# A change to a kernel

A Trainium2 kernel in Tile for eight cores. Each change is traced through the code before it is run; then its result is given, and at the end why.

## The inputs

From the reference program:

~~~python
D_MODEL = 1024
BATCH = 1
SEQ = 256
DEPTH = 2
CHUNK = 64
Q_BLOCK = 128
HEAD_DIM = 64
FOX_HEADS = 6
SB_HEADS = 6
FOX_WIDTH = FOX_HEADS * HEAD_DIM
SB_WIDTH = SB_HEADS * HEAD_DIM
MIX_WIDTH = D_MODEL
SSM_WIDTH = MIX_WIDTH - FOX_WIDTH - SB_WIDTH
SSM_GROUP = 16
SSM_GROUPS = SSM_WIDTH // SSM_GROUP
SSM_STATE = 64
D_FF = 3584
N_EXPERTS = 8
TOP_K = 2
N_DENSE_LAYERS = (DEPTH + 1) // 2
N_MOE_LAYERS = DEPTH // 2
EPS = 1e-6
PROJ_SIZES = (
    FOX_WIDTH, FOX_WIDTH, FOX_WIDTH, FOX_HEADS,
    SB_WIDTH, SB_WIDTH, SB_WIDTH,
    SSM_WIDTH,
)
PROJ_WIDTH = sum(PROJ_SIZES)
PROJ_SPLITS = [int(v) for v in np.cumsum(PROJ_SIZES)[:-1]]
kernel_name = "hybrid_fox_stickbreak_s5_moe_trunk"
~~~

## The kernel

This version passes the check below.

~~~python
import numpy as np
import ml_dtypes
from concourse import mybir
import concourse.bass as bass
BF = mybir.dt.bfloat16
F32 = mybir.dt.float32
HF = mybir.dt.float16
I32 = mybir.dt.int32
ACT = mybir.ActivationFunctionType
ALU = mybir.AluOpType
AX = mybir.AxisListType
G8 = [list(range(8))]
AXES = ("core_a", "core_b", "hbm")
NEG = -1.0e30
EPS = 1e-6
CAP = 128
NA, NB = 10, 3
BUD0 = (5.2, 6.0)
BUD1 = (5.2, 7.0)
BUD_FFN = 15.0
BUD_A2A = 4.4
BUD_H1 = 9.5
BUD_MOE = 3.2
PRE, PRE_C = 3, 88
TIERS = (56, 64, 72, 80, 88, 96, 104, 112, 120, 128)
ARM_ENGINES = [mybir.EngineType.PE, mybir.EngineType.Activation, mybir.EngineType.DVE, mybir.EngineType.SP]
SET6 = "natural_log_exp_and_others"
PI2 = 6.283185307179586
def input_shard_spec():
    return {
        "x": (None, AXES, None),
        "dense_w_gate": (None, None, AXES),
        "dense_w_up": (None, None, AXES),
        "dense_w_down": (None, AXES, None),
        "ssm_a_re": (None, AXES, None),
        "ssm_a_im": (None, AXES, None),
        "ssm_log_dt": (None, AXES),
        "ssm_b_re": (None, AXES, None, None),
        "ssm_b_im": (None, AXES, None, None),
        "ssm_c_re": (None, AXES, None, None),
        "ssm_c_im": (None, AXES, None, None),
        "ssm_d": (None, AXES),
        "moe_w_gate": (None, AXES, None, None),
        "moe_w_up": (None, AXES, None, None),
        "moe_w_down": (None, AXES, None, None),
    }
def _consts():
    p = np.arange(128)[:, None]
    f = np.arange(128)[None, :]
    one = np.ones((128, 128))
    parts = {
        "ident": (p == f) * 1.0,
        "meanD": one / 1024.0,
        "tri": (p <= f) * 1.0,
        "ones": one,
        "ntri": (p >= f) * -8.0,
        "nones": one * -8.0,
        "maskF": np.where(f <= p, 0.0, NEG),
        "maskS": np.where(p < f, 0.0, NEG),
        "blk64": (p // 64 == f // 64) / 64.0,
        "blk16": (p // 16 == f // 16) / 16.0,
        "stri": (p < f) * 1.0,
        "sumT": ((f < 64) & (f // 32 == (f % 32) // 16) & (f % 16 == p % 16)) * 1.0,
        "cmask": ((p // 64 == f // 16) & (f < 32)) * 1.0,
    }
    names = list(parts)
    cb = np.concatenate([parts[n] for n in names], axis=1).astype(ml_dtypes.bfloat16)
    return names, cb
def kernel(tc, ins, outs):
    nc = tc.nc
    GP, SY = nc.gpsimd, nc.sync
    info_ns = mybir.DependencyInfo(mybir.DependencyClass.NoSync, mybir.DependencyReason.DATA)
    info_sync = mybir.DependencyInfo(mybir.DependencyClass.Sync, mybir.DependencyReason.DATA)
    in_order = [False]
    def order(later, earlier):
        tc.add_manual_dep(later.ins, earlier.ins.name, info_ns, reason="order")
        return later
    class InOrder:
        def __init__(self, engine):
            self.engine, self.last = engine, None
        def __getattr__(self, name):
            f = getattr(self.engine, name)
            def call(*args, **kw):
                op = f(*args, **kw)
                if in_order[0]:
                    if self.last is not None:
                        order(op, self.last)
                    self.last = op
                return op
            return call
    V, S, PE = InOrder(nc.vector), InOrder(nc.scalar), InOrder(nc.tensor)
    def keep_order(on):
        in_order[0] = on
        for e in (V, S, PE):
            e.last = None
    pid = SY.partition_id()
    vpid = nc.vector.partition_id()
    S.preload_act_table_set(SET6)
    def tt(out, a, b, op, eng=None):
        return (eng or V).tensor_tensor(out, a, b, op)
    def ts(out, a, s1, s2, op0, op1=None, eng=None):
        if op1 is None:
            return (eng or V).tensor_scalar(out, a, s1, None, op0)
        return (eng or V).tensor_scalar(out, a, s1, s2, op0, op1)
    def stt(out, a, s, b, op0, op1):
        return V.scalar_tensor_tensor(out, a, s, b, op0, op1)
    def mm(out, lhsT, rhs, start, stop):
        return PE.matmul(out, lhsT=lhsT, rhs=rhs, start=start, stop=stop, skip_group_check=True)
    def exchange(dst, src, **pat):
        with tc.collective(replica_groups=G8, shared_outs=[dst], sems=1) as cc:
            (recv,) = cc.sems
            inc = cc.remote_dma_broadcast_einops(dst, src, remote_sem=recv, **pat)
            cc.wait_inc(recv, inc, acquire=[dst])
    names, cb_np = _consts()
    cb_d = nc.inline_tensor(cb_np, name="cb_d")
    eye_d = nc.inline_tensor(np.eye(8, dtype=np.float32), name="eye_d")
    cpool_cm = tc.sbuf_pool(name="cpool", bufs=1)
    cp = cpool_cm.__enter__()
    wpool_cm = tc.sbuf_pool(name="wpool", bufs=1)
    wp = wpool_cm.__enter__()
    mpool_cm = tc.sbuf_pool(name="mpool", bufs=1)
    mp = mpool_cm.__enter__()
    ps_cm = tc.psum_pool(name="ps", bufs=1)
    ps = ps_cm.__enter__()
    def bank(i, shape, dt, name):
        return ps.tile(shape, dt, tag=f"b{i}", name=name)
    x_loc = cp.tile([32, 1024], BF, name="x_loc")
    S.dma_start(out=x_loc[:], in_=ins["x"][0])
    rowA = cp.tile([16, 128], BF, name="rowA")
    rowS = cp.tile([6, 128], BF, name="rowS")
    rowC = cp.tile([6, 128], BF, name="rowC")
    rowB = cp.tile([24, 128], BF, name="rowB")
    cb = cp.tile([128, 128 * len(names)], BF, name="cb")
    S.dma_start(out=cb[:, 0:256], in_=cb_d[:, 0:256])
    S.dma_start(out=rowA[:], in_=ins["attn_norm"].rearrange("l (k p) -> (l k) p", p=128))
    V.memset(rowC[:], 0.0)
    id16 = cp.tile([128, 128], HF, name="id16")
    GP.tensor_copy(id16[:], cb[:, 0:128])
    K = {n: cb[:, i * 128:(i + 1) * 128] for i, n in enumerate(names)}
    triones = cb[:, names.index("tri") * 128:(names.index("tri") + 2) * 128]
    iof = cp.tile([128, 256], F32, name="iof")
    GP.iota(iof[:], [[1, 256]], base=0, channel_multiplier=0, allow_small_or_imprecise_dtypes=True)
    onehot = cp.tile([128, 8], F32, name="onehot")
    one32 = cp.tile([33, 1], F32, name="one32")
    V.memset(one32[:], 1.0)
    epsc = cp.tile([128, 1], F32, name="epsc")
    V.memset(epsc[:], EPS)
    epsb = cp.tile([128, 1], F32, name="epsb")
    V.memset(epsb[0:64], 0.0)
    V.memset(epsb[64:128], EPS)
    NCH = 7
    def chunk_src(kind, c):
        if kind == "d":
            return ins["moe_w_down"][0, 0].rearrange("(b p) d -> p b d", p=128)[:, c * 4:(c + 1) * 4, :]
        w = ins["moe_w_gate" if kind == "g" else "moe_w_up"]
        return w[0, 0].rearrange("(k p) f -> p k f", p=128)[:, :, c * 512:(c + 1) * 512]
    def chunk_tile(pool, kind, c, tag=None):
        shape = [128, 4, 1024] if kind == "d" else [128, 8, 512]
        return pool.tile(shape, BF, name=f"ch_{kind}{c}", tag=tag or f"ch_{kind}{c}")
    chunks = {}
    corder = []
    for c in range(NCH):
        corder += [("g", c), ("u", c)]
    corder += [("d", c) for c in range(NCH)]
    gate_on = {}
    hd6 = pid % 6
    l0_cm = tc.tile_pool(name="l0", bufs=1, side="right")
    l0 = l0_cm.__enter__()
    def load_win(l, pool, dma):
        win = pool.tile([128, 8, 417], BF, name=f"win{l}")
        src = ins["w_in"][l].rearrange("(k p) c -> p k c", p=128)
        def uf():
            dma(win[:, :, 384:416], src[:, :, bass.ds(pid * 32 + 2310, 32)])
            dma(win[:, :, 416:417], src[:, :, bass.ds(hd6 + 1152, 1)])
        def qkv(ms=range(3), dma=dma):
            for m in ms:
                for i in range(2):
                    dma(win[:, :, 128 * m + 64 * i:128 * m + 64 * i + 64], src[:, :, bass.ds(hd6 * 64 + (1158 * i + 384 * m), 64)])
        return win, uf, qkv
    def sdma(out, in_):
        SY.dma_start(out=out, in_=in_)
    win0, ld_uf, ld_qkv = load_win(0, l0, sdma)
    sbw = cp.tile([128, 2, 2, 16], BF, name="sbw")
    scw = cp.tile([32, 2, 2, 2, 64], BF, name="scw")
    dsk = cp.tile([32, 2], BF, name="dsk")
    bfor = cp.tile([128, 12], BF, name="bfor")
    wglu_raw = cp.tile([128, 2, 2, 256], BF, name="wglu_raw")
    wglu = cp.tile([128, 2, 2, 256], BF, name="wglu")
    SY.dma_start(out=rowS[0:2, :], in_=ins["ssm_a_re"].rearrange("l g n -> l (g n)"))
    SY.dma_start(out=rowS[2:4, :], in_=ins["ssm_a_im"].rearrange("l g n -> l (g n)"))
    SY.dma_start(out=rowS[4:6, :].rearrange("l (g n) -> l g n", g=2), in_=ins["ssm_log_dt"][:, :].unsqueeze(2).broadcast_to([2, 2, 64]))
    ld_uf()
    ld_qkv([0])
    sdma(sbw[:, :, 0, :], ins["ssm_b_re"].rearrange("l g n c -> (g n) l c"))
    sdma(sbw[:, :, 1, :], ins["ssm_b_im"].rearrange("l g n c -> (g n) l c"))
    def mid_params():
        for i, nm in enumerate(("ssm_c_re", "ssm_c_im")):
            for r in range(2):
                sdma(scw[:, :, i, r, :], ins[nm].rearrange("l g c n -> (g c) l n"))
        sdma(dsk[:], ins["ssm_d"].rearrange("l c -> c l"))
    def first_params():
        sdma(rowC[0:2, 0:64], ins["fox_q_norm"][:, :])
        sdma(rowC[2:4, 0:64], ins["fox_k_norm"][:, :])
        sdma(onehot[:], eye_d[bass.ds(pid, 1), :].broadcast_to([128, 8]))
        sdma(bfor[:], ins["b_forget"].rearrange("l h -> (l h)").unsqueeze(0).broadcast_to([128, 12]))
        sdma(cb[:, 256:], cb_d[:, 256:])
        sdma(rowC[4:6, :].rearrange("l (i d) -> l i d", i=2), ins["out_norm"][:, 0:768].rearrange("l (i c) -> l i c", i=2)[:, :, bass.ds(hd6 * 64, 64)])
    def late_params():
        sdma(rowB[0:16, :], ins["ffn_norm"].rearrange("l (k p) -> (l k) p", p=128))
        for l in range(2):
            sdma(rowB[16 + 2 * l:18 + 2 * l, :].rearrange("j (r c) -> j r c", r=8), ins["out_norm"][l, 768:1024].rearrange("(r j c) -> j r c", j=2, c=16))
            sdma(rowB[20 + 2 * l:22 + 2 * l, :].rearrange("j (r c) -> j r c", r=8), ins["ssm_b_glu"][l].rearrange("(r j c) -> j r c", j=2, c=16))
        for l in range(2):
            for j in range(2):
                sdma(wglu_raw[:, l, j, :], ins["ssm_w_glu"][l].rearrange("(r j c) d -> j r c d", j=2, c=16)[j])
        sdma(wr[:], ins["moe_w_router"][0].rearrange("(k p) e -> p k e", p=128))
    wr = cp.tile([128, 8, 8], BF, name="wr")
    prfA = cp.tile([128, 16], F32, name="prfA")
    prfS = cp.tile([128, 6], F32, name="prfS")
    prfC = cp.tile([128, 6], F32, name="prfC")
    prfB = cp.tile([128, 28], F32, name="prfB")
    dskf = cp.tile([32, 2], F32, name="dskf")
    def turn(row, n, dst):
        pp0 = bank(7, [128, n], BF, "pp0")
        PE.transpose(pp0[:], row[:], K["ident"][0:n, 0:n])
        V.tensor_copy(dst, pp0[:])
    def params_b():
        turn(rowB, 24, prfB[:, 0:24])
        ts(prfB[:, 24:28], prfB[:, 20:24], -1.0, None, ALU.mult)
    def prep_glu():
        for l in range(2):
            GP.tensor_copy(wglu[:, l].rearrange("p j (m s e) -> p j m s e", m=2, s=8), wglu_raw[:, l].rearrange("p j (s m e) -> p j m s e", m=2, s=8))
    sins = []
    scx = cp.tile([128, 20, 2], F32, name="scx")
    tabs = [cp.tile([128, 2, 256], F32, name=f"tab{l}") for l in range(2)]
    MAGIC = 12582912.0
    TWO_PI = 6.2831852
    def frac_s(eng, dst_s, src, scr):
        ts(scr, src, MAGIC, None, ALU.add, eng=eng)
        ts(scr, scr, -MAGIC, None, ALU.add, eng=eng)
        tt(dst_s, src, scr, ALU.subtract, eng)
    def frac_c(eng, dst_c, dst_s, scr):
        ts(dst_c, dst_s, 0.25, None, ALU.add, eng=eng)
        frac_s(eng, dst_c, dst_c, scr)
    def prep_ssm(tpl):
        are, aim, ldt = prfS[:, 0:2], prfS[:, 2:4], prfS[:, 4:6]
        dt, mag, th, r0, scr, cs, sn, den, u1, u2, cre, cim = (scx[:, i, :] for i in range(12))
        fr = scx[:, 12:14, :]
        order(S.activation(dt, ldt, ACT.Exp), last_norm[0])
        order(tt(th, dt, aim, ALU.mult), last_h[0])
        tt(mag, dt, are, ALU.mult)
        S.activation(mag, mag, ACT.Exp)
        ts(r0, th, 1.0 / PI2, None, ALU.mult)
        frac_s(V, fr[:, 1, :], r0, scr)
        frac_c(V, fr[:, 0, :], fr[:, 1, :], scr)
        sins.append(S.activation(scx[:, 14:16, :], fr, ACT.Sin, scale=TWO_PI))
    def prep_tab(l, tpl):
        t1 = tpl.tile([128, 256], F32, name=f"prt{l}", tag="tz")
        t2 = tpl.tile([128, 256], F32, name=f"prs{l}", tag="yr")
        tf = tpl.tile([128, 2, 256], F32, name=f"ptf{l}", tag="m1")
        ts(t1[:], iof[:], scx[:, 13, l:l + 1], None, ALU.mult)
        frac_s(V, tf[:, 1, :], t1[:], t2[:])
        frac_c(V, tf[:, 0, :], tf[:, 1, :], t2[:])
        return S.activation(tabs[l][:], tf[:], ACT.Sin, scale=TWO_PI)
    def prep_coef():
        are, aim = prfS[:, 0:2], prfS[:, 2:4]
        dt, mag, th, r0, scr, cs, sn, den, u1, u2, cre, cim = (scx[:, i, :] for i in range(12))
        tt(den, are, are, ALU.mult)
        tt(u1, aim, aim, ALU.mult)
        tt(den, den, u1, ALU.add)
        V.reciprocal(den, den)
        tt(cs, scx[:, 14, :], mag, ALU.mult)
        tt(sn, scx[:, 15, :], mag, ALU.mult)
        ts(cs, cs, -1.0, None, ALU.add)
        tt(u1, cs, are, ALU.mult)
        tt(u2, sn, aim, ALU.mult)
        tt(u1, u1, u2, ALU.add)
        tt(cre, u1, den, ALU.mult)
        tt(u1, sn, are, ALU.mult)
        tt(u2, cs, aim, ALU.mult)
        tt(u1, u1, u2, ALU.subtract)
        tt(cim, u1, den, ALU.mult)
    def prep_layer(l, apl, tpl):
        P = {}
        P["fn"] = prfB[:, 8 * l:8 * l + 8]
        P["ons"] = prfB[:, 16 + 2 * l:18 + 2 * l]
        P["nbg"] = prfB[:, 24 + 2 * l:26 + 2 * l]
        P["ona"] = prfC[:, 4 + l:5 + l]
        cre, cim = scx[:, 10, l:l + 1], scx[:, 11, l:l + 1]
        P["tab"] = tabs[l]
        P["mag"] = scx[:, 1, l:l + 1]
        rf = apl.tile([128, 2], F32, name=f"rf{l}")
        bs = tpl.tile([128, 8], F32, name="bs")
        P["gqk"], P["bf"] = rf[0:64, 0:1], rf[:, 1:2]
        sb = sbw[:, l]
        bb = tpl.tile([128, 2, 16], F32, name="bb")
        bt = tpl.tile([128, 2, 16], F32, name="bt")
        bw = tpl.tile([128, 2, 32], BF, name="bw")
        bT = apl.tile([32, 2, 128], BF, name=f"bT{l}")
        cT = apl.tile([128, 3, 32], BF, name=f"cT{l}")
        dD = apl.tile([32, 32], BF, name=f"dD{l}")
        def part_b():
            ts(bb[:, 0, :], sb[:, 0, :], cre, None, ALU.mult)
            ts(bt[:, 0, :], sb[:, 1, :], cim, None, ALU.mult)
            ts(bb[:, 1, :], sb[:, 1, :], cre, None, ALU.mult)
            ts(bt[:, 1, :], sb[:, 0, :], cim, None, ALU.mult)
            V.memset(bw[:], 0.0)
            for j in range(2):
                sl = slice(64 * j, 64 * j + 64)
                ch = slice(16 * j, 16 * j + 16)
                tt(bw[sl, 0, ch], bb[sl, 0, :], bt[sl, 0, :], ALU.subtract)
                tt(bw[sl, 1, ch], bb[sl, 1, :], bt[sl, 1, :], ALU.add)
            pb = bank(7, [32, 2, 128], BF, f"pb{l}")
            for i in range(2):
                PE.transpose(pb[:, i, :], bw[:, i, :], K["ident"])
            V.tensor_copy(bT[:], pb[:])
        def part_f():
            stt(rf[0:64, 0:1], prfC[0:64, l:l + 1], 0.125, prfC[0:64, 2 + l:3 + l], ALU.mult, ALU.mult)
            tt(bs[:, 0:6], bfor[:, 6 * l:6 * l + 6], onehot[:, 0:6], ALU.mult)
            V.tensor_reduce(rf[:, 1:2], bs[:, 0:6], AX.X, ALU.add)
        def part_c():
            pc = bank(7, [128, 2, 32], BF, f"pc{l}")
            for i in range(2):
                PE.transpose(pc[:, i, :], scw[:, l, i].rearrange("c r n -> c (r n)"), K["ident"][0:32, 0:32])
            cm = K["cmask"][:, 0:32]
            tt(cT[:, 0, :], pc[:, 0, :], cm, ALU.mult)
            stt(cT[:, 1, :], pc[:, 0, :], -1.0, cm, ALU.mult, ALU.mult)
            stt(cT[:, 2, :], pc[:, 1, :], -1.0, cm, ALU.mult, ALU.mult)
            V.tensor_copy(dskf[:], dsk[:])
            ts(dD[:], K["ident"][0:32, 0:32], dskf[:, l:l + 1], None, ALU.mult)
        P["bT"], P["cT"], P["dD"] = bT, cT, dD
        P["parts"] = (part_b, part_f, part_c)
        return P
    last_norm = [None]
    last_h = [None]
    def norm_local(xT, gain, h_out, tpl, after=None):
        sq = tpl.tile([128, 8, 32], BF, name="nsq")
        tt(sq[:], xT, xT, ALU.mult)
        pm = bank(6, [128, 32], F32, "pm")
        for k in range(8):
            mm(pm[:], K["meanD"], sq[:, k, :], k == 0, k == 7)
        xg = tpl.tile([128, 8, 32], F32, name="nxg")
        GP.tensor_tensor(xg[:], xT, gain.unsqueeze(2).broadcast_to([128, 8, 32]), ALU.mult)
        rs = tpl.tile([128, 32], F32, name="nrs")
        lnop = S.activation(rs[:], pm[:], ACT.Ln, bias=epsc[:])
        if after is not None:
            order(lnop, after)
        last_norm[0] = S.activation(rs[:], rs[:], ACT.Exp, scale=-0.5)
        rb = rs[:].unsqueeze(1).broadcast_to([128, 8, 32])
        last_h[0] = tt(h_out, xg[:], rb, ALU.mult)
    def warm(after, n, b=4):
        pd = bank(b, [128, 256], F32, "pwarm")
        for i in range(n):
            w = mm(pd[:], K["ident"], cb[:, 0:256], True, True)
            if i == 0 and after is not None:
                tc.add_manual_dep(w.ins, after.ins.name, info_sync, reason="warm")
    def gather_h(h_loc, tpl):
        hall = tpl.tile([128, 8, 8, 32], HF, name="hall")
        warm(last_h[0], 13)
        exchange(hall[:].rearrange("p r k t -> p r (k t)"), h_loc[:].rearrange("p k t -> p (k t)"), repeat="R p f -> S p R f")
        return hall
    def attention(l, win, P, wo, hall, xT, tpl, set6, bud):
        rhs = [hall[:, :, k, :] for k in range(8)]
        pu = bank(2, [128, 264], F32, "pu")
        pqk = bank(0, [128, 2, 256], F32, "pqk")
        pv = bank(1, [128, 256], F32, "pv")
        tab, bT, cT = P["tab"], P["bT"], P["cT"]
        def qkv(i, ks):
            for k in ks:
                dst = pv[:] if i == 2 else pqk[:, i, :]
                mm(dst, win[:, k, 128 * i:128 * i + 128], rhs[k], k == 0, k == 7)
        keep_order(True)
        for k in range(8):
            mm(pu[0:33, 0:256], win[:, k, 384:417], rhs[k], k == 0, k == 7)
        ub = tpl.tile([32, 256], HF, name="ub")
        V.tensor_copy(ub[:], pu[0:32, 0:256])
        frow = tpl.tile([33, 256], F32, name="frow", tag="frow")
        order(S.copy(frow[32:33, :], pu[32:33, 0:256]), set6)
        if l == 0:
            P["parts"][0]()
        qkv(0, range(4))
        pbu = bank(6, [128, 2, 256], F32, "pbu")
        for i in range(2):
            mm(pbu[:, i, :], bT[:, i, :], ub[:], i == 0, i == 1)
        cosb = tab[:, 0:1, :].broadcast_to([128, 2, 256])
        sinb = tab[:, 1:2, :].broadcast_to([128, 2, 256])
        m1 = tpl.tile([128, 2, 256], F32, name="m1", tag="m1")
        m2 = tpl.tile([128, 2, 256], F32, name="m2", tag="m2")
        tt(m1[:], pbu[:], cosb, ALU.mult)
        tt(m2[:], pbu[:], sinb, ALU.mult)
        qkv(0, range(4, 8))
        pfc = pu[:, 256:258]
        for j in range(2):
            mm(pfc[:, j:j + 1], frow[32:33, 128 * j:128 * j + 128], one32[32:33, :], j == 0, j == 1)
        if l == 0:
            turn(rowC, 6, prfC[:])
            P["parts"][1]()
        nx = tpl.tile([128, 2], F32, name="nx")
        ts(nx[:], pfc, P["bf"], -1.0, ALU.add, ALU.mult)
        fe = tpl.tile([128, 2], F32, name="fe")
        ts(fe[:], nx[:], 60.0, None, ALU.min)
        S.activation(fe[:], fe[:], ACT.Exp)
        S.activation(fe[:], fe[:], ACT.Ln, bias=1.0)
        qkv(1, range(8))
        qkv(2, range(5))
        vr = tpl.tile([128, 2, 256], F32, name="vr")
        GP.tensor_tensor(vr[:, 0, :], m1[:, 0, :], m2[:, 1, :], ALU.add)
        GP.tensor_tensor(vr[:, 1, :], m1[:, 1, :], m2[:, 0, :], ALU.subtract)
        magb = P["mag"].broadcast_to([128, 256])
        gr = tpl.tile([128, 2, 256], F32, name="gr", tag="gr")
        q1 = tpl.tile([128, 2, 256], BF, name="q1")
        q2 = tpl.tile([128, 2, 256], BF, name="q2")
        V.tensor_tensor_scan(gr[:, 0, :], magb, vr[:, 0, :], 0.0, ALU.mult, ALU.add)
        GP.tensor_tensor(q1[:, 0, :], gr[:, 0, :], tab[:, 0, :], ALU.mult)
        fs = tpl.tile([128, 2], F32, name="fs")
        tt(fs[:], nx[:], fe[:], ALU.max)
        spt = tpl.tile([128, 2, 384], BF, name="spt")
        fl = tpl.tile([128, 2], F32, name="fl")
        fhb = tpl.tile([128, 2], BF, name="fhb")
        fh = tpl.tile([128, 2], F32, name="fh")
        V.tensor_copy(fhb[:], fs[:])
        V.tensor_copy(fh[:], fhb[:])
        tt(fl[:], fs[:], fhb[:], ALU.subtract)
        V.tensor_tensor_scan(gr[:, 1, :], magb, vr[:, 1, :], 0.0, ALU.mult, ALU.add)
        GP.tensor_tensor(q1[:, 1, :], gr[:, 1, :], tab[:, 0, :], ALU.mult)
        ts(spt[:, 1, 0:256], triones, fl[:, 0:1], None, ALU.mult)
        ts(spt[:, 1, 256:384], triones[:, 0:128], fl[:, 1:2], None, ALU.mult)
        for i in range(2):
            tt(q2[:, i, :], gr[:, i, :], tab[:, 1, :], ALU.mult)
        sq = tpl.tile([64, 2, 256], BF, name="sqqk")
        S.activation(sq[:], pqk[0:64], ACT.Square)
        sbqk = tpl.tile([128, 2, 256], HF, name="sbqk")
        S.copy(sbqk[64:128], pqk[64:128])
        pms = bank(3, [64, 2, 256], F32, "pms")
        mm(pms[:], K["blk64"][0:64, 0:64], sq[:], True, True)
        qkv(2, range(5, 8))
        rqk = tpl.tile([64, 2, 256], F32, name="rqk")
        S.activation(rqk[:], pms[:], ACT.Ln, bias=epsc[0:64, :])
        S.activation(rqk[:], rqk[:], ACT.Exp, scale=-0.5)
        S.activation(spt[:, 0, 0:256], triones, ACT.Copy, scale=fh[:, 0:1])
        S.activation(spt[:, 0, 256:384], triones[:, 0:128], ACT.Copy, scale=fh[:, 1:2])
        pz = bank(4, [128, 384], F32, "pz")
        sq_, sk_ = sbqk[64:128, 0, :], sbqk[64:128, 1, :]
        mm(pz[:, 0:256], sk_[:, 0:128], sq_, True, False)
        mm(pz[:, 256:384], sk_[:, 128:256], sq_[:, 128:256], False, False)
        mm(pz[:, 0:128], K["ident"], K["maskS"], False, False)
        mm(pz[:, 256:384], K["ident"], K["maskS"], False, False)
        qn = tpl.tile([64, 256], HF, name="qn")
        kn = tpl.tile([64, 256], HF, name="kn")
        tz = tpl.tile([128, 384], F32, name="tz", tag="tz")
        stt(qn[:], pqk[0:64, 0, :], P["gqk"], rqk[:, 0, :], ALU.mult, ALU.mult)
        tt(kn[:], pqk[0:64, 1, :], rqk[:, 1, :], ALU.mult)
        if l == 0:
            P["parts"][2]()
        pyy = bank(2, [32, 256], F32, "pyy")
        mm(pyy[:], P["dD"][:], ub[:], True, False)
        mm(pyy[:], cT[:, 0, :], q1[:, 0, :], False, False)
        mm(pyy[:], cT[:, 2, :], q2[:, 0, :], False, False)
        mm(pyy[:], cT[:, 1, :], q2[:, 1, :], False, False)
        mm(pyy[:], cT[:, 2, :], q1[:, 1, :], False, True)
        gb = tpl.tile([32, 256], HF, name="gb")
        gbop = V.tensor_copy(gb[:], pyy[:])
        pf = bank(5, [128, 384], F32, "pf")
        mm(pf[:, 0:128], K["ident"], K["maskF"], True, False)
        mm(pf[:, 256:384], K["ident"], K["maskF"], False, False)
        for h in (1, 0):
            mm(pf[:, 0:128], K["ones"], spt[:, h, 0:128], False, False)
            mm(pf[:, 128:384], K["ones"], spt[:, h, 0:256], False, False)
            mm(pf[:, 256:384], K["ones"], spt[:, h, 256:384], False, False)
        vt = tpl.tile([128, 256], HF, name="vt")
        S.copy(vt[:], pv[:])
        pvt = bank(1, [128, 2, 128], HF, "pvt")
        for j in range(2):
            PE.transpose(pvt[:, j, :], vt[:, 128 * j:128 * j + 128], id16[:])
        vb = tpl.tile([128, 2, 128], HF, name="vb")
        mm(pf[:, 0:128], qn[:, 0:128], kn[:, 0:128], False, False)
        mm(pf[:, 128:384], qn[:, 128:256], kn[:, 0:256], False, True)
        S.copy(vb[:], pvt[:])
        ts(tz[:], pz[:], 480.0, None, ALU.min)
        S.activation(tz[:], tz[:], ACT.Exp, scale=0.125)
        S.activation(tz[:], tz[:], ACT.Ln, bias=1.0)
        pump(bud[0], gbop)
        yall = tpl.tile([128, 2, 32], HF, name="yall")
        exchange(yall[:], gb[:], rearrange="R (j c) (S t) -> S (R c) j t", sizes={"j": 2, "c": 16, "S": 8})
        nm = tpl.tile([128, 2], F32, name="nm")
        V.tensor_reduce(nm[:, 0:1], pf[:, 0:128], AX.X, ALU.max, negate=True)
        V.tensor_reduce(nm[:, 1:2], pf[:, 128:384], AX.X, ALU.max, negate=True)
        sp = tpl.tile([128, 384], HF, name="sp")
        stt(sp[:], pz[:], 0.125, tz[:], ALU.mult, ALU.max)
        pr = tpl.tile([128, 384], HF, name="pr")
        S.activation(pr[:, 0:128], pf[:, 0:128], ACT.Exp, bias=nm[:, 0:1])
        S.activation(pr[:, 128:384], pf[:, 128:384], ACT.Exp, bias=nm[:, 1:2])
        ppt = bank(0, [128, 384], HF, "ppt")
        mm(pz[:, 0:256], K["ntri"], sp[:, 0:256], False, False)
        mm(pz[:, 128:256], K["nones"], sp[:, 256:384], False, False)
        mm(pz[:, 256:384], K["ntri"], sp[:, 256:384], False, True)
        for i in range(3):
            PE.transpose(ppt[:, 128 * i:128 * i + 128], pr[:, 128 * i:128 * i + 128], id16[:])
        az = tpl.tile([128, 384], HF, name="az")
        S.activation(az[:], pz[:], ACT.Exp, scale=0.125)
        ptb = tpl.tile([128, 384], HF, name="ptb")
        V.tensor_copy(ptb[:], ppt[:])
        gw = tpl.tile([128, 2, 32], F32, name="gw")
        gall = tpl.tile([128, 2, 32], HF, name="gall")
        tt(gw[:], yall[:], yall[:], ALU.mult)
        ts(gw[:], gw[:], 0.044715, 1.0, ALU.mult, ALU.add)
        tt(gw[:], gw[:], yall[:], ALU.mult)
        py = bank(3, [128, 256], F32, "py")
        mm(py[64:128, :], vb[:, 0, 64:128], az[:, 0:256], True, False)
        mm(py[64:128, 128:256], vb[:, 1, 64:128], az[:, 256:384], False, True)
        mm(py[0:64, :], vb[:, 0, 0:64], ptb[:, 0:256], True, False)
        mm(py[0:64, 128:256], vb[:, 1, 0:64], ptb[:, 256:384], False, True)
        pss = bank(6, [1, 256], F32, "pss")
        mm(pss[:], K["ones"][:, 0:1], ptb[:, 0:256], True, False)
        mm(pss[:, 128:256], K["ones"][:, 0:1], ptb[:, 256:384], False, True)
        S.activation(gw[:], gw[:], ACT.Exp, scale=-1.5957691216057308)
        ts(gw[:], gw[:], 1.0, None, ALU.add)
        V.reciprocal(gw[:], gw[:])
        tt(gall[:], gw[:], yall[:], ALU.mult)
        ysq = tpl.tile([128, 256], BF, name="ysq")
        S.activation(ysq[:], py[:], ACT.Square)
        se = tpl.tile([1, 256], BF, name="se")
        S.activation(se[:], pss[:], ACT.Square, scale=EPS ** 0.5)
        pym = bank(5, [128, 256], F32, "pym")
        mm(pym[:], K["blk64"], ysq[:], True, False)
        mm(pym[0:64], K["ones"][0:1, 0:64], se[:], False, True)
        if l == 0:
            params_b()
            prep_glu()
        pgl = bank(1, [128, 2, 32], F32, "pgl")
        for m in range(2):
            for k in range(2):
                mm(pgl[:, m, :], wglu[:, l, k, 128 * m:128 * m + 128], gall[:, k, :], m == 0 and k == 0, k == 1)
        yr = tpl.tile([128, 256], F32, name="yr", tag="yr")
        S.activation(yr[:], pym[:], ACT.Ln, bias=epsb[:])
        S.activation(yr[:], yr[:], ACT.Exp, scale=-0.5)
        mixT = tpl.tile([128, 256], HF, name="mixT")
        pump(bud[1], stt(mixT[:], py[:], P["ona"], yr[:], ALU.mult, ALU.mult))
        mixall = tpl.tile([128, 8, 32], HF, name="mixall")
        exchange(mixall[:], mixT[:], rearrange="R p (S t) -> S p R t")
        th = tpl.tile([128, 2, 32], F32, name="glth")
        for m in range(2):
            S.activation(th[:, m, :], pgl[:, m, :], ACT.Exp, bias=P["nbg"][:, m:m + 1], scale=-1.0)
        ts(th[:], th[:], 1.0, None, ALU.add)
        V.reciprocal(th[:], th[:])
        gs = tpl.tile([128, 2, 32], F32, name="gs")
        tt(gs[:], th[:], gall[:], ALU.mult)
        gsq = tpl.tile([128, 2, 32], BF, name="gsq")
        S.activation(gsq[:], gs[:], ACT.Square)
        pgm = bank(1, [128, 2, 32], F32, "pgm")
        mm(pgm[:], K["blk16"], gsq[:], True, True)
        grs = tpl.tile([128, 2, 32], F32, name="grs")
        S.activation(grs[:], pgm[:], ACT.Ln, bias=epsc[:])
        S.activation(grs[:], grs[:], ACT.Exp, scale=-0.5)
        mixs = tpl.tile([128, 2, 32], HF, name="mixs")
        for m in range(2):
            stt(mixs[:, m, :], gs[:, m, :], P["ons"][:, m:m + 1], grs[:, m, :], ALU.mult, ALU.mult)
        force(wo)
        pw = bank(7, [128, 8, 32], F32, "pw")
        for k in range(8):
            r = mixall[:, k, :] if k < 6 else mixs[:, k - 6, :]
            for m in range(8):
                mm(pw[:, m, :], wo[:, k, 128 * m:128 * m + 128], r, m == 0 and k == 0, k == 7)
        x1 = mp.tile([128, 8, 32], F32, name="xT", bufs=2)
        tt(x1[:], pw[:], xT, ALU.add)
        keep_order(False)
        return x1
    def reduce_add(pT, xT, tpl):
        pall = mp.tile([128, 8, 256], HF, name="pall", tag="pall")
        exchange(pall[:], pT[:].rearrange("p s k t -> p s (k t)"), rearrange="R p S f -> S p R f")
        pr_ = bank(7, [128, 256], F32, "pred")
        for r in range(8):
            mm(pr_[:], K["ident"], pall[:, r, :], r == 0, r == 7)
        x1 = mp.tile([128, 8, 32], F32, name="xT", bufs=2)
        tt(x1[:], pr_[:].rearrange("p (k t) -> p k t", k=8), xT, ALU.add)
        return x1
    pT_last = [None]
    def partial_out(l, mk, pT):
        for hf in range(4):
            pd = bank(3 + hf % 3, [128, 2, 256], F32, "pd")
            for i in range(2):
                mk(2 * hf + i, pd[:, i, :], i == 0)
            dst = pT[:, :, 2 * hf:2 * hf + 2, :]
            src = pd[:].rearrange("p k (s t) -> p s k t", s=8)
            if hf % 2 == 0:
                pT_last[0] = V.tensor_copy(dst, src)
            else:
                S.copy(dst, src)
    act_cm = tc.tile_pool(name="act", bufs=1)
    ap_ = act_cm.__enter__()
    px = bank(6, [128, 8, 32], BF, "px")
    for k in range(8):
        PE.transpose(px[:, k, :], x_loc[:, 128 * k:128 * k + 128], K["ident"][0:32, 0:32])
    x0 = mp.tile([128, 8, 32], F32, name="xT", bufs=2)
    V.tensor_copy(x0[:], px[:])
    turn(rowA, 16, prfA[:])
    turn(rowS, 6, prfS[:])
    h_loc = mp.tile([128, 8, 32], HF, name="hloc", bufs=2)
    norm_local(x0[:], prfA[:, 0:8], h_loc[:], ap_)
    late_win = []
    ld_qkv([1, 2], lambda out, in_: late_win.append(SY.dma_start(out=out, in_=in_)))
    tc.add_manual_dep(late_win[0].ins, last_h[0].ins.name, info_sync, reason="behind the exchange")
    for a, b in zip(late_win[1:], late_win):
        order(a, b)
    first_params()
    hall = gather_h(h_loc, ap_)
    prep_ssm(ap_)
    sins.append(prep_tab(0, ap_))
    prep_coef()
    P0 = prep_layer(0, cp, ap_)
    P1 = prep_layer(1, cp, ap_)
    for i, sn_ in enumerate(sins):
        order(sn_, last_norm[0] if i == 0 else sins[i - 1])
    set6 = order(S.preload_act_table_set(SET6), sins[-1])
    dg_ = l0.tile([128, 8, 448], BF, name="dwg")
    du_ = l0.tile([128, 8, 448], BF, name="dwu")
    dd_ = l0.tile([128, 4, 1024], BF, name="dwd")
    hist = []
    pend = []
    DEPTH = 5
    def push(out, in_, us):
        pend.append((out, in_, us))
    def pump(us=1e9, after=None, paced=True):
        t = 0.0
        while pend and t + pend[0][2] / 2 < us:
            out, in_, c = pend.pop(0)
            t += c
            d = SY.dma_start(out=out, in_=in_)
            if after is not None:
                tc.add_manual_dep(d.ins, after.ins.name, info_sync, reason="pace")
                after = None
            if hist:
                order(d, hist[-1])
            if paced and len(hist) >= DEPTH:
                tc.add_manual_dep(d.ins, hist[-DEPTH].ins.name, info_sync, reason="pace")
            hist.append(d)
    def force(t):
        while any(o.tensor.name == t[:].tensor.name for o, _, _ in pend):
            pump(pend[0][2])
    def load_wo(l, pool):
        wo = pool.tile([128, 8, 1024], BF, name=f"wo{l}")
        src = ins["w_out"][l]
        for h in range(2):
            ks = slice(3 * h, 3 * h + 3)
            push(wo[0:64, ks, :], src[0:384, :].rearrange("(k p) d -> p k d", p=64)[:, ks, :], 1.19)
            push(wo[64:128, ks, :], src[384:768, :].rearrange("(k p) d -> p k d", p=64)[:, ks, :], 1.19)
        for j in range(2):
            push(wo[:, 6 + j, :], src[768:1024, :].rearrange("(r j c) d -> j r c d", j=2, c=16)[j], 0.8)
        return wo
    def fill_chunk(key, flat):
        n = 4 if key[0] == "d" else 8
        t = flat.rearrange("p (b d) -> p b d", b=n)
        chunks[key] = t
        src = chunk_src(*key)
        n = n // 4
        for h in range(4):
            push(t[:, n * h:n * h + n, :], src[:, n * h:n * h + n, :], 0.79)
    def load_chunk(pool, key):
        fill_chunk(key, chunk_tile(pool, *key)[:].rearrange("p b d -> p (b d)"))
    wo0 = load_wo(0, l0)
    for t, nm in ((dg_, "dense_w_gate"), (du_, "dense_w_up")):
        src = ins[nm][0].rearrange("(k p) f -> p k f", p=128)
        for h in range(4):
            push(t[:, 2 * h:2 * h + 2, :], src[:, 2 * h:2 * h + 2, :], 0.7)
    for b in range(3):
        push(dd_[:, b, :], ins["dense_w_down"][0, 128 * b:128 * b + 128], 0.8)
    push(dd_[0:64, 3, :], ins["dense_w_down"][0, 384:448], 0.4)
    win1, ld_uf, ld_qkv = load_win(1, ap_, lambda out, in_: push(out, in_, 0.7))
    ld_uf()
    ld_qkv()
    for key in corder[:NA]:
        load_chunk(wp, key)
    pump(1.2)
    mid_params()
    pump(3.6)
    late_params()
    pump(5.0)
    x1 = attention(0, win0, P0, wo0, hall, x0[:], ap_, set6, BUD0)
    h_loc = mp.tile([128, 8, 32], HF, name="hloc", bufs=2)
    norm_local(x1[:], P0["fn"], h_loc[:], ap_)
    hall = gather_h(h_loc, ap_)
    pump(BUD_FFN, last_norm[0])
    for t in (dg_, du_, dd_):
        force(t)
    hid = ap_.tile([128, 4, 256], HF, name="hid")
    sin1 = prep_tab(1, ap_)
    order(sin1, last_norm[0])
    for part in P1["parts"]:
        part()
    for b in range(4):
        n = 128 if b < 3 else 64
        pg = bank(b % 3, [128, 2, 256], F32, "pg")
        for i, w in enumerate((dg_, du_)):
            for k in range(8):
                mm(pg[0:n, i, :], w[:, k, 128 * b:128 * b + n], hall[:, :, k, :], k == 0, k == 7)
        th = ap_.tile([128, 256], F32, name="fth", bufs=2)
        ftanh = order(S.activation(th[0:n], pg[0:n, 0, :], ACT.Tanh, scale=0.5), sin1)
        stt(th[0:n], th[0:n], 1.0, pg[0:n, 0, :], ALU.add, ALU.mult)
        stt(hid[0:n, b, :], th[0:n], 0.5, pg[0:n, 1, :], ALU.mult, ALU.mult)
    set6 = order(S.preload_act_table_set(SET6), ftanh)
    pT = mp.tile([128, 8, 8, 32], HF, name="pT")
    def mk_dense(m, out, first):
        for b in range(4):
            n = 128 if b < 3 else 64
            mm(out, dd_[0:n, b, 128 * m:128 * m + 128], hid[0:n, b, :], first and b == 0, b == 3)
    partial_out(0, mk_dense, pT)
    pump(BUD_A2A, pT_last[0])
    x2 = reduce_add(pT, x1[:], ap_)
    l0_cm.__exit__(None, None, None)
    bpool_cm = tc.tile_pool(name="bpool", bufs=1, side="right", reuse_waits="tile")
    bp = bpool_cm.__enter__()
    queued = pend[:]
    pend.clear()
    wo1 = load_wo(1, bp)
    pend.extend(queued)
    for key in corder[NA:NA + NB]:
        load_chunk(bp, key)
    h_loc = mp.tile([128, 8, 32], HF, name="hloc", bufs=2)
    norm_local(x2[:], prfA[:, 8:16], h_loc[:], ap_, after=set6)
    hall = gather_h(h_loc, ap_)
    pump(BUD_H1, last_norm[0])
    force(win1)
    x3 = attention(1, win1, P1, wo1, hall, x2[:], ap_, set6, BUD1)
    h_loc = mp.tile([128, 8, 32], HF, name="hloc", bufs=2)
    norm_local(x3[:], P1["fn"], h_loc[:], ap_)
    act_cm.__exit__(None, None, None)
    late_cm = tc.tile_pool(name="late", bufs=1, reuse_waits="tile")
    lp = late_cm.__enter__()
    hrow = lp.tile([32, 1040], HF, name="hrow")
    hr = lp.tile([128, 2, 1040], HF, name="hr")
    sel = lp.tile([128, 2, CAP], BF, name="sel")
    hg = lp.tile([128, 8, CAP], HF, name="hg")
    selT = lp.tile([CAP, 2, 128], HF, name="selT")
    gc = lp.tile([CAP, 1], F32, name="gc")
    hd = lp.tile([128, 28, CAP], BF, name="hd")
    yTb = lp.tile([128, 8, CAP], BF, name="yTb")
    yb = lp.tile([CAP, 1024], BF, name="yb")
    GP.memset(yTb[:], 0.0)
    rest = corder[NA + NB:]
    NLP = 3
    for key in rest[:NLP]:
        load_chunk(lp, key)
    wo1v = wo1[:].rearrange("p k d -> p (k d)").rearrange("p (h f) -> p h f", h=2)
    for i, key in enumerate(rest[NLP:NLP + 2]):
        fill_chunk(key, wo1v[:, i, :])
    reused = rest[NLP + 2:]
    plg = bank(1, [32, 8], F32, "plg")
    for k in range(8):
        mm(plg[:], h_loc[:, k, :], wr[:, k, :], k == 0, k == 7)
    top = mp.tile([32, 8], F32, name="top")
    V.max(top[:], plg[:])
    gt = mp.tile([32, 4], F32, name="gt")
    ge = mp.tile([32, 3, 8], F32, name="ge")
    gexp = S.activation(gt[:, 0:1], top[:, 0:1], ACT.Exp, bias=top[:, 1:2], scale=-1.0)
    ts(ge[:, 0, :], plg[:], top[:, 0:1], None, ALU.is_ge)
    stt(ge[:, 1, :], plg[:], top[:, 1:2], ge[:, 0, :], ALU.is_ge, ALU.subtract)
    ts(gt[:, 1:2], gt[:, 0:1], 1.0, None, ALU.add)
    V.reciprocal(gt[:, 2:3], gt[:, 1:2])
    stt(ge[:, 2, :], ge[:, 1, :], gt[:, 0:1], ge[:, 0, :], ALU.mult, ALU.add)
    phs = [bank(b, [32, 512], HF, "ph") for b in (0, 3)]
    for k in range(8):
        PE.transpose(phs[k // 4][:, 128 * (k % 4):128 * (k % 4) + 128], h_loc[:, k, :], id16[:])
    hcop = S.copy(hrow[:, 0:512], phs[0][:])
    V.tensor_copy(hrow[:, 512:1024], phs[1][:])
    ts(hrow[:, 1024:1032], ge[:, 2, :], gt[:, 2:3], None, ALU.mult)
    hlast = stt(hrow[:, 1032:1040], ge[:, 2, :], gt[:, 2:3], hrow[:, 1024:1032], ALU.mult, ALU.subtract)
    x3p = mp.tile([128, 2, 8, 32], BF, name="x3p")
    GP.tensor_copy(x3p[:, 0], x3[:])
    GP.tensor_tensor(x3p[:, 1], x3[:], x3p[:, 0], ALU.subtract)
    pump(BUD_MOE, hlast)
    pump(4.8, paced=False)
    pred = [bank((2, 7)[n], [32, 512], F32, "pred") for n in range(2)]
    for k in range(8):
        for i in range(2):
            op = mm(pred[k // 4][:, 128 * (k % 4):128 * (k % 4) + 128], x3p[:, i, k, :], K["ident"], k % 4 == 0 and i == 0, False)
            if k == 0 and i == 0:
                tc.add_manual_dep(op.ins, hlast.ins.name, info_sync, reason="behind the rows")
    warm(hlast, 5)
    order(order(nc.scalar.preload_act_table_set("exp_and_others"), gexp), hcop)
    exchange(hr[:], hrow[:], repeat="R (j p) f -> S (R p) j f", sizes={"p": 16})
    gate = mp.tile([128, 2], F32, name="gate")
    ghi = hr[:, :, bass.ds(vpid + 1024, 1)].rearrange("p j o -> p (j o)")
    glo = hr[:, :, bass.ds(vpid + 1032, 1)].rearrange("p j o -> p (j o)")
    mkb = mp.tile([128, 2], BF, name="mkb")
    ts(mkb[:], ghi, 0.0, None, ALU.is_gt)
    NT = len(TIERS)
    tier = mp.tile([1, 16], F32, name="tier")
    for i, c in enumerate(TIERS):
        GP.memset(tier[:, i:i + 1], c + 0.5)
    pcn = bank(6, [1, 1], F32, "pcn")
    for j in range(2):
        mm(pcn[:], K["ones"][:, 0:1], mkb[:, j:j + 1], j == 0, j == 1)
    ge_ = mp.tile([1, 16], F32, name="tge")
    cnt = mp.tile([1, 1], I32, name="cnt")
    ts(ge_[:, 0:NT], tier[:, 0:NT], pcn[:], None, ALU.is_lt)
    with nc.allow_low_precision("a count of at most 16"):
        V.tensor_reduce(cnt[:], ge_[:, 0:NT], AX.X, ALU.add)
    mk_ = mp.tile([128, 2], F32, name="mk_")
    ts(mk_[:], ghi, 0.0, None, ALU.is_gt)
    pp = bank(5, [128, 4], F32, "pp")
    mm(pp[:, 0:1], K["stri"], mkb[:, 0:1], True, True)
    mm(pp[:, 1:2], K["stri"], mkb[:, 1:2], False, False)
    mm(pp[:, 1:2], K["ones"], mkb[:, 0:1], False, True)
    pos = mp.tile([128, 4], F32, name="pos")
    V.tensor_copy(pos[:, 0:2], pp[:, 0:2])
    ghl = mp.tile([128, 2, 2], BF, name="ghl")
    tt(gate[:], ghi, glo, ALU.add)
    V.tensor_copy(ghl[:, :, 0], gate[:])
    tt(ghl[:, :, 1], gate[:], ghl[:, :, 0], ALU.subtract)
    pT = mp.tile([128, 2, 2, 512], BF, name="pTr", tag="pT")
    def select(base):
        for j in range(2):
            ts(sel[:, j, :], iof[:, base:base + CAP], pos[:, j:j + 1], mk_[:, j:j + 1], ALU.is_equal, ALU.mult)
        for q in range(2):
            pgt = bank(3 + q, [128, 4, CAP], F32, "pgt")
            for kk in range(4):
                k = 4 * q + kk
                for j in range(2):
                    mm(pgt[:, kk, :], hr[:, j, 128 * k:128 * k + 128], sel[:, j, :], kk == 0 and j == 0, j == 1)
            (V.tensor_copy if q == 0 else S.copy)(hg[:, 4 * q:4 * q + 4, :], pgt[:])
        pst = bank(1, [CAP, 2, 128], BF, "pst")
        for j in range(2):
            PE.transpose(pst[:, j, :], sel[:, j, :], K["ident"])
        pgc = bank(6, [CAP, 2], F32, "pgc")
        for j in range(2):
            mm(pgc[:], sel[:, j, :], ghl[:, j, :], j == 0, j == 1)
        V.tensor_reduce(gc[:], pgc[:], AX.X, ALU.add)
        ts(selT[:], pst[:], gc[:], None, ALU.mult)
    def block(b2, c0, c1, getw):
        pb2 = bank((0, 1, 3, 4)[b2 % 4], [128, 2, 2, c1 - c0], F32, "pb2")
        for bb in range(2):
            b = 2 * b2 + bb
            c, r = b // 4, b % 4
            for i, kd in enumerate("gu"):
                w = getw(kd, c)
                for k in range(8):
                    mm(pb2[:, i, bb, :], w[:, k, 128 * r:128 * r + 128], hg[:, k, c0:c1], k == 0 and i == 0 and bb == 0, k == 7)
        th = mths[b2 % 2][:, :, 0:c1 - c0]
        S.activation(th, pb2[:, 0], ACT.Tanh, scale=0.5)
        stt(th, th, 1.0, pb2[:, 0], ALU.add, ALU.mult)
        stt(hd[:, 2 * b2:2 * b2 + 2, c0:c1], th, 0.5, pb2[:, 1], ALU.mult, ALU.mult)
    def expert(C, getw, done=0):
        for b2 in range(14):
            if b2 >= done:
                block(b2, 0, C, getw)
            elif C > PRE_C:
                block(b2, PRE_C, C, getw)
        pys = [bank(5 + n, [128, 4, C], F32, "pyd") for n in range(2)]
        steps = [(b, range(8)) for b in range(20)] + [(b, range(4 * n, 4 * n + 4)) for n in range(2) for b in range(20, 28)]
        for b, ms in steps:
            w = getw("d", b // 4)
            for m in ms:
                mm(pys[m // 4][:, m % 4, :], w[:, b % 4, 128 * m:128 * m + 128], hd[:, b, 0:C], b == 0 and m % 4 == 0, b == 27)
        V.tensor_copy(yTb[:, 0:4, 0:C], pys[0][:])
        S.copy(yTb[:, 4:8, 0:C], pys[1][:])
    def combine(accumulate):
        for n in range(2):
            pyt = bank(n, [CAP, 512], BF, "pyt")
            for m in range(4):
                PE.transpose(pyt[:, 128 * m:128 * m + 128], yTb[:, 4 * n + m, :], K["ident"])
            if n == 0:
                V.tensor_copy(yb[:, 0:512], pyt[:])
            else:
                S.copy(yb[:, 512:1024], pyt[:])
        for i in range(4):
            n, j = i // 2, i % 2
            pd = bank(3 + i, [128, 512], F32, "pd")
            mm(pd[:], selT[:, j, :], yb[:, 512 * n:512 * n + 512], True, True)
            dst = pT[:, n, j, :]
            if accumulate:
                tt(dst, pd[:], dst, ALU.add)
            elif j == 0:
                V.tensor_copy(dst, pd[:])
            else:
                S.copy(dst, pd[:])
    mths = [mp.tile([128, 2, CAP], F32, name=f"mth{i}") for i in range(2)]
    tier_reg = nc.values_load(cnt[0:1, 0:1], engines=ARM_ENGINES, min_val=0, max_val=NT)
    by_engine = {e: tier_reg for e in ARM_ENGINES}
    tc.switch_hint(by_engine, NT + 1, label="tier")
    select(0)
    for b2 in range(PRE):
        block(b2, 0, PRE_C, lambda kd, c: chunks[(kd, c)])
    hist0, pend0 = list(hist), list(pend)
    chunks0 = dict(chunks)
    firsts = [chunks0[k] for k in corder[:len(reused)]]
    for arm in tc.Switch(by_engine, NT + 1, hint="tier"):
        hist[:] = hist0
        pend[:] = pend0
        pump()
        chunks.clear()
        chunks.update(chunks0)
        def getw(kd, c):
            key = (kd, c)
            if key not in chunks:
                i = reused.index(key)
                fill_chunk(key, firsts[i].rearrange("p b d -> p (b d)"))
                pump()
            return chunks[key]
        expert(TIERS[min(arm, NT - 1)], getw, PRE)
        combine(False)
        if arm == NT:
            cache = {}
            def getw2(kd, c):
                if cache.get(kd, (None,))[0] != c:
                    i = "gud".index(kd)
                    t = chunks0[corder[i]].rearrange("p b d -> p (b d)").rearrange("p (b d) -> p b d", b=4 if kd == "d" else 8)
                    SY.dma_start(out=t, in_=chunk_src(kd, c))
                    cache[kd] = (c, t)
                return cache[kd][1]
            select(CAP)
            expert(CAP, getw2)
            combine(True)
        warm(None, 14, b=0)
    hist[:] = hist0
    pallr = mp.tile([128, 2, 2, 512], BF, name="pallr", tag="pall")
    orow = mp.tile([32, 2, 512], BF, name="orow")
    oall = chunks0[corder[-NCH - 1]].rearrange("p b d -> p (b d)")[:, 0:2048].rearrange("p (n j f) -> p n j f", n=2, j=2)
    od = outs[0][0].rearrange("(r j p) f -> j r p f", j=2, p=16)
    def exchange2(dst, src, **pat):
        with tc.collective(replica_groups=G8, shared_outs=[dst[:, n] for n in range(2)], sems=2) as cc:
            incs = [cc.remote_dma_broadcast_einops(dst[:, n], src[:, n], remote_sem=cc.sems[n], **pat) for n in range(2)]
            for n in range(2):
                cc.wait_inc(cc.sems[n], incs[n], acquire=[dst[:, n]])
                yield n
    for n in exchange2(pallr[:], pT[:], rearrange="R (S p) j f -> S (R p) j f", sizes={"p": 16, "S": 8}):
        for j in range(2):
            mm(pred[n][:], K["sumT"][:, 32 * j:32 * j + 32], pallr[:, n, j, :], False, j == 1)
        (S.copy if n else V.tensor_copy)(orow[:, n, :], pred[n][:])
    for n in exchange2(oall, orow[:], repeat="R (j p) f -> S (R p) j f", sizes={"p": 16}):
        for j in range(2):
            (SY if j else S).dma_start(out=od[j][:, :, 512 * n:512 * n + 512], in_=oall[:, n, j, :])
    late_cm.__exit__(None, None, None)
    bpool_cm.__exit__(None, None, None)
    ps_cm.__exit__(None, None, None)
    mpool_cm.__exit__(None, None, None)
    wpool_cm.__exit__(None, None, None)
    cpool_cm.__exit__(None, None, None)
~~~

## The check

Each version is built for the chip and then run in the instruction-level simulator with its race detector on. The run must end, and the outputs must be finite and agree with the reference within bounds. A version can fail by a data race, a semaphore race, a deadlock, NaN or inf, wrong values, a read of memory that it has not written, or a refusal by the build. The simulator fills memory that was never written with NaN and refuses most reads of bytes that still belong to an earlier tile. Tile gives a tile its slot at its first write; tiles of one tag take their slots in the order in which the code first writes them, while other ready work may be reordered; a deadlock over slots is found when the kernel is built.

## Change 1, to the kernel above

~~~diff
--- before.py
+++ after.py
@@ -21,7 +21,6 @@
 BUD_A2A = 4.4
 BUD_H1 = 9.5
 BUD_MOE = 3.2
-PRE, PRE_C = 3, 88
 TIERS = (56, 64, 72, 80, 88, 96, 104, 112, 120, 128)
 ARM_ENGINES = [mybir.EngineType.PE, mybir.EngineType.Activation, mybir.EngineType.DVE, mybir.EngineType.SP]
 SET6 = "natural_log_exp_and_others"
@@ -801,6 +800,7 @@
     mm(pp[:, 0:1], K["stri"], mkb[:, 0:1], True, True)
     mm(pp[:, 1:2], K["stri"], mkb[:, 1:2], False, False)
     mm(pp[:, 1:2], K["ones"], mkb[:, 0:1], False, True)
+    warm(None, 4)
     pos = mp.tile([128, 4], F32, name="pos")
     V.tensor_copy(pos[:, 0:2], pp[:, 0:2])
     ghl = mp.tile([128, 2, 2], BF, name="ghl")
@@ -826,25 +826,31 @@
             mm(pgc[:], sel[:, j, :], ghl[:, j, :], j == 0, j == 1)
         V.tensor_reduce(gc[:], pgc[:], AX.X, ALU.add)
         ts(selT[:], pst[:], gc[:], None, ALU.mult)
-    def block(b2, c0, c1, getw):
-        pb2 = bank((0, 1, 3, 4)[b2 % 4], [128, 2, 2, c1 - c0], F32, "pb2")
+    def block(b2, C, getw):
+        pb2 = bank((3, 4, 0, 1)[(b2 + 2) % 4], [128, 2, 2, C], F32, "pb2")
         for bb in range(2):
             b = 2 * b2 + bb
             c, r = b // 4, b % 4
             for i, kd in enumerate("gu"):
                 w = getw(kd, c)
                 for k in range(8):
-                    mm(pb2[:, i, bb, :], w[:, k, 128 * r:128 * r + 128], hg[:, k, c0:c1], k == 0 and i == 0 and bb == 0, k == 7)
-        th = mths[b2 % 2][:, :, 0:c1 - c0]
+                    mm(pb2[:, i, bb, :], w[:, k, 128 * r:128 * r + 128], hg[:, k, 0:C], k == 0 and i == 0 and bb == 0, k == 7)
+        th = mths[b2 % 2][:, :, 0:C]
         S.activation(th, pb2[:, 0], ACT.Tanh, scale=0.5)
         stt(th, th, 1.0, pb2[:, 0], ALU.add, ALU.mult)
-        stt(hd[:, 2 * b2:2 * b2 + 2, c0:c1], th, 0.5, pb2[:, 1], ALU.mult, ALU.mult)
-    def expert(C, getw, done=0):
-        for b2 in range(14):
-            if b2 >= done:
-                block(b2, 0, C, getw)
-            elif C > PRE_C:
-                block(b2, PRE_C, C, getw)
+        stt(hd[:, 2 * b2:2 * b2 + 2, 0:C], th, 0.5, pb2[:, 1], ALU.mult, ALU.mult)
+    def expert(C, getw, pre=None):
+        if pre:
+            S.activation(thx[:], pre[0][:], ACT.Tanh, scale=0.5)
+            stt(thx[:], thx[:], 1.0, pre[0][:], ALU.add, ALU.mult)
+            stt(hx, thx[:], 0.5, pre[1][:], ALU.mult, ALU.mult)
+        for b2 in range(2 if pre else 0, 14):
+            block(b2, C, getw)
+            if pre and b2 == 5:
+                phx = bank(6, [128, 4, CAP], BF, "phx")
+                for b in range(4):
+                    PE.transpose(phx[:, b, :], hx[:, 128 * b:128 * b + 128], K["ident"])
+                S.copy(hd[:, 0:4, 0:C], phx[:, :, 0:C])
         pys = [bank(5 + n, [128, 4, C], F32, "pyd") for n in range(2)]
         steps = [(b, range(8)) for b in range(20)] + [(b, range(4 * n, 4 * n + 4)) for n in range(2) for b in range(20, 28)]
         for b, ms in steps:
@@ -878,8 +884,14 @@
     by_engine = {e: tier_reg for e in ARM_ENGINES}
     tc.switch_hint(by_engine, NT + 1, label="tier")
     select(0)
-    for b2 in range(PRE):
-        block(b2, 0, PRE_C, lambda kd, c: chunks[(kd, c)])
+    pre = []
+    for i, kd in enumerate("gu"):
+        p0 = bank(i, [CAP, 512], F32, "p0")
+        for k in range(8):
+            mm(p0[:], hg[:, k, :], chunks[(kd, 0)][:, k, :], k == 0, k == 7)
+        pre.append(p0)
+    hx = yb[:, 0:512]
+    thx = mp.tile([CAP, 512], F32, name="thx", tag="pall")
     hist0, pend0 = list(hist), list(pend)
     chunks0 = dict(chunks)
     firsts = [chunks0[k] for k in corder[:len(reused)]]
@@ -896,7 +908,7 @@
                 fill_chunk(key, firsts[i].rearrange("p b d -> p (b d)"))
                 pump()
             return chunks[key]
-        expert(TIERS[min(arm, NT - 1)], getw, PRE)
+        expert(TIERS[min(arm, NT - 1)], getw, pre)
         combine(False)
         if arm == NT:
             cache = {}
~~~

### Trace

1. Hunks, in order.
- The constants `PRE, PRE_C` go.
- `warm(None, 4)` is added after the `pp` matmuls: tag b4, tile `pwarm` [128,256] F32, four matmuls.
- `block` takes `C` in place of `c0, c1`, and its bank is `(3, 4, 0, 1)[(b2 + 2) % 4]`.
- `expert` takes `pre`. With it, three elementwise operations write `thx` and `hx`, the loop starts at b2=2, and after b2=5 four transposes go to `phx` (tag b6) and a copy goes to `hd[:, 0:4, 0:C]`.
- Before the Switch, 16 matmuls write two `p0` tiles (tags b0, b1, [128,512] F32). `hx` is a view of `yb`; `thx` is [128,512] F32 under tag "pall".
- The arm call passes `pre`.

2. Are the removed names still used? `PRE` and `PRE_C` stood in the constants, in `expert`, in the loop after `select(0)` and in the arm call. All four are rewritten. The second-round call `expert(CAP, getw2)` gets `pre=None`. No stale name is left.

3. `warm(None, 4)`: `pwarm` takes 256 × 4 = 1024 bytes of bank 4, and each matmul starts and stops its own group. The next b4 tile is `pgt` with q=1 in `select`. No instruction reads `pwarm`, so its release follows its last matmul. `after` is None, so the `after is not None` test skips the dependency. This closes.

4. Bank order in `block`. The trips give b2=0: index 2, bank 0; b2=1: index 3, bank 1; b2=2: index 0, bank 3; b2=3: bank 4; b2=4: bank 0; b2=5: bank 1; b2=13: index 3, bank 1. This is the same map as `(0, 1, 3, 4)[b2 % 4]`. A full tile is 2·2·128·4 = 2048 bytes, one bank. Nothing moves here.

5. Are the `p0` operands legal? The stationary operand `hg[:, k, :]` is [128,128] and the moving operand `chunks[(kd, 0)][:, k, :]` is [128,512]. The output has 512 fp32 columns, exactly one 2 KiB bank, as the Trainium skill's PSUM page allows. Each bank holds one group, with start at k=0 and stop at k=7. Chunks g0 and u0 are the first two keys of `corder[:NA]`, and their loads are traced far earlier. `hg` is written whole by the two copies in `select`. Legal and initialised.

6. Arithmetic of the pre part. Row c of `p0` is token slot c, and column f is feature f of chunk 0. `thx` becomes (tanh(g/2)+1)·g, and `hx` becomes 0.5·thx·u, the same function as `block`. Each `stt` takes one PSUM and one SBUF tensor, so the one-PSUM-input limit holds. Transposing `hx[:, 128 * b:128 * b + 128]` gives features 128b to 128b+127 on partitions, with slots along the free axis. That is `hd` block b for b=0..3, the blocks that b2=0 and b2=1 would have made. bf16 goes into bf16 PSUM at 4·128·2 = 1024 bytes, with unit step and even length. Values match.

7. Does `hd` have every element that is read? For C=56, `hd[:, 0:4, 0:56]` comes from `phx` and blocks 4..27 from b2=2..13. The down matmuls read `hd[:, b, 0:C]`. In arm NT the second call writes all 28 blocks. `yTb` beyond C remains zero from its memset. No unwritten column is read.

8. `hx` aliases `yb[:, 0:512]`. The transposes read it after b2=5, and `combine` overwrites `yb` later. Both name the same tile, so Tile sees the write after read. Closed by `hx = yb[:, 0:512]` being a view and not a second tile.

9. `thx` under tag "pall" is 2048 bytes, against 4096 for `pall`; no growth. The old `pall` was last read in `reduce_add`. The later `pallr` is first written by `exchange2`, after the last arm, and `shared_outs` names it, so its readiness comes after `thx` is released. No overlap in code order.

10. Chunk reuse: `rest` has 8 keys. Three go to `lp`, two to `wo1v`, and d4, d5, d6 go into g0, u0, g1. The `p0` matmuls read g0 and u0 before the Switch. Block b2=2 reads g1 before `getw("d", 6)` refills it. Dependencies are on the same tiles; this closes.

11. Bank 6: `pgc` is read by the reduce in `select`, then `phx` is written and read in the arm, then `pys[1]`. Each has its reader before the next first write, inside one arm. Fine.

12. Banks 0 and 1 across the Switch. `p0` is written outside, by `mm(p0[:], hg[:, k, :], ...)`, and read inside by `S.activation(thx[:], pre[0][:], ...)` and two `stt` lines. `tc.Switch(by_engine, NT + 1, ...)` traces 11 arms, and every one contains those reads. In arm 0, b2=2 and b2=3 use banks 3 and 4, but b2=4 asks for a new `pb2` under tag b0, and b2=5 one under b1. The pool has `bufs=1`. When does the `p0` slot come back?

13. A tile's release depends on all its accessors. The accessors of `p0[0]` include the `activation` and `stt` of arms 1 to 10, traced after arm 0. The arm-0 `pb2` of b2=4 therefore needs a slot whose release waits on code that follows it, while the one b0 slot is held. The readers in arms 1..10 cannot be interleaved with arm 0's instructions, since each arm is a discrete unit. That is a cycle over slots.

14. Does any earlier line do the same? In the old code the tiles that cross the Switch and are read in arms (`hd`, `hg`, `selT`, `yTb` among them) have tags never reused in an arm, and the last pre-Switch `pb2` tiles were consumed before it. `pred` crosses in banks 2 and 7, which no arm takes. Chunk refills use views of the same tiles rather than new tiles. So a slot given up inside each arm by a tile from outside is new with `p0`. How Switch places releases is not printed; a builder that released per arm would remove the cycle.

15. Weighing. Arithmetic, operand rules, initialisation and refills all close. The one open item is the `p0` slots: with a single release after all accessors, the first arm cannot obtain banks 0 and 1, and the build would report a slot deadlock. The competing outcome is a pass, if releases are made separately in each arm. The forecast is a deadlock found at build, with moderate confidence.

Verdict before the run: it deadlocks (chance of passing: 45 in 100).

### Result

The version deadlocked.

~~~text
concourse.bass_interp.DeadlockException: Deadlock detected!
Tile pb2_1573 (needed by I-1574, InstMatmult from kernel.py::83) is waiting for a slot of tag 'b0' of pool 'ps' (bufs=1); all of that tag's slots are held by p0_1462.
Tile pb2_1609 (needed by I-1610, InstMatmult from kernel.py::83) is waiting for a slot of tag 'b1' of pool 'ps' (bufs=1); all of that tag's slots are held by p0_1471.
Tile pb2_1795 (needed by I-1796, InstMatmult from kernel.py::83) is waiting for a slot of tag 'b3' of pool 'ps' (bufs=1); all of that tag's slots are held by pb2_1651.
Tile pb2_1831 (needed by I-1832, InstMatmult from kernel.py::83) is waiting for a slot of tag 'b4' of pool 'ps' (bufs=1); all of that tag's slots are held by pb2_1687.
If the tiles on a line above must be live at the same time, raise bufs= for their tag or give some of them another tag.
Core 0, ins I-1575, InstMatmult from kernel.py::83 deadlocked waiting for instruction I-1574, InstMatmult from kernel.py::83 to start in instruction I-1575
Core 0, ins I-1576, InstMatmult from kernel.py::83 deadlocked waiting for instruction I-1575, InstMatmult from kernel.py::83 to start in instruction I-1576
Core 0, ins I-1583, InstMatmult from kernel.py::83 deadlocked waiting for instruction I-1582, InstMatmult from concourse/kernels/
~~~

## Why change 1 failed

Another version passed the same check. Against the failing version (the hunks that bear on the fault; one other is left out):

~~~diff
--- before.py
+++ after.py
@@ -818,7 +818,7 @@
                 for j in range(2):
                     mm(pgt[:, kk, :], hr[:, j, 128 * k:128 * k + 128], sel[:, j, :], kk == 0 and j == 0, j == 1)
             (V.tensor_copy if q == 0 else S.copy)(hg[:, 4 * q:4 * q + 4, :], pgt[:])
-        pst = bank(1, [CAP, 2, 128], BF, "pst")
+        pst = bank(5, [CAP, 2, 128], BF, "pst")
         for j in range(2):
             PE.transpose(pst[:, j, :], sel[:, j, :], K["ident"])
         pgc = bank(6, [CAP, 2], F32, "pgc")
@@ -827,7 +827,7 @@
         V.tensor_reduce(gc[:], pgc[:], AX.X, ALU.add)
         ts(selT[:], pst[:], gc[:], None, ALU.mult)
     def block(b2, C, getw):
-        pb2 = bank((3, 4, 0, 1)[(b2 + 2) % 4], [128, 2, 2, C], F32, "pb2")
+        pb2 = bank(3 + b2 % 3, [128, 2, 2, C], F32, "pb2")
         for bb in range(2):
             b = 2 * b2 + bb
             c, r = b // 4, b % 4
@@ -861,7 +861,7 @@
         S.copy(yTb[:, 4:8, 0:C], pys[1][:])
     def combine(accumulate):
         for n in range(2):
-            pyt = bank(n, [CAP, 512], BF, "pyt")
+            pyt = bank(3 + n, [CAP, 512], BF, "pyt")
             for m in range(4):
                 PE.transpose(pyt[:, 128 * m:128 * m + 128], yTb[:, 4 * n + m, :], K["ident"])
             if n == 0:
@@ -870,7 +870,7 @@
                 S.copy(yb[:, 512:1024], pyt[:])
         for i in range(4):
             n, j = i // 2, i % 2
-            pd = bank(3 + i, [128, 512], F32, "pd")
+            pd = bank((5, 6, 3, 4)[i], [128, 512], F32, "pd")
             mm(pd[:], selT[:, j, :], yb[:, 512 * n:512 * n + 512], True, True)
             dst = pT[:, n, j, :]
             if accumulate:
@@ -922,7 +922,8 @@
             select(CAP)
             expert(CAP, getw2)
             combine(True)
-        warm(None, 14, b=0)
+        for _ in range(14):
+            mm(pre[0][:, 0:256], K["ident"], cb[:, 0:256], True, True)
     hist[:] = hist0
     pallr = mp.tile([128, 2, 2, 512], BF, name="pallr", tag="pall")
     orow = mp.tile([32, 2, 512], BF, name="orow")
~~~

The change writes two `p0` tiles before the Switch, `p0 = bank(i, [CAP, 512], F32, "p0")`, under tags b0 and b1 of pool `ps`, each with one slot. Their readers, `S.activation(thx[:], pre[0][:], ...)` and the two `stt` lines, stand in `expert`, which every arm of `tc.Switch` traces. A tile is released only after all its accessors.

In the first arm, `block` with b2=4 needs a new `pb2` in bank 0 and b2=5 one in bank 1. Those slots are held by `p0`, whose remaining readers lie in arms that come after. The message states it: pb2_1573 waits for b0, held by p0_1462; pb2_1609 for b1, held by p0_1471. The b3 and b4 lines are likely consequences: pb2_1795 and pb2_1831 wait for slots held by pb2_1651 and pb2_1687, blocks that follow the two stalled ones and reuse their `mths` tiles.

The repair cures it by keeping b0 and b1 out of the arms: `block` uses `3 + b2 % 3`, `pyt` uses `3 + n`, and the closing warm matmuls write `pre[0]` instead of a new b0 tile. All three are needed. `pst`, called again in the last arm, leaves bank 1 for bank 5, and `pd` keeps to banks 3 to 6, where it already was, in an order that fits the move of `pyt` to banks 3 and 4.

On a chip. The build stops while the instructions are being ordered, so no program exists and nothing reaches a chip.

The trace in hindsight. The forecast was right. Steps 12 and 13 decided it: `p0` crosses into all 11 arms while b2=4 and b2=5 ask for its tags. The result settles the doubt of steps 14 and 15: releases are not made separately in each arm.

Step 14's "the last pre-Switch `pb2` tiles were consumed before it" holds: in the old code the `stt` lines of `block` consume them before the Switch. Step 10's "`rest` has 8 keys" recounts as 21 − 13 = 8; the three left are d4, d5, d6, which holds. Step 4's bank map recounts too. 

Step 12 listed only `block`; the tags also recur in `pst`, `pyt` and the closing `warm`. Step 14 rested partly on an unprinted builder rule.

To carry over. When a PSUM tile is written before a Switch and read inside its arms, check that no code in any arm first writes another tile of that tag, because with `bufs=1` the slot stays held until the readers of every arm are done.
